# A change to a kernel

A Trainium2 kernel in raw Bass. Each change is traced through the code before it is run; then its result is given, and at the end why.

## The inputs

From the reference program:

~~~python
D_MODEL = 1024
BATCH = 1
SEQ = 512
DEPTH = 1
DEC_BATCH = 8
DEC_SEQ = 4
PAST_LEN = 4096
PAGE_SIZE = 128
N_META = 16
EPS = 1e-6
GDN_HEADS = 8
GDN_DK = 64
GDN_DV = 64
CONV_W = 4
GDN_CHUNK = 64
MLA_HEADS = 8
MLA_D_NOPE = 64
MLA_D_ROPE = 32
MLA_D_V = 64
Q_LORA = 384
KV_LORA = 256
ROPE_THETA = 10000.0
Q_BLOCK = 128
D_FF = 4 * D_MODEL
GDN_QK_W = GDN_HEADS * GDN_DK
GDN_V_W = GDN_HEADS * GDN_DV
CONV_CH = 2 * GDN_QK_W + GDN_V_W
MLA_V_W = MLA_HEADS * MLA_D_V
MIX_WIDTH = GDN_V_W + MLA_V_W
IN_SIZES = (CONV_CH, GDN_V_W, GDN_HEADS, GDN_HEADS, Q_LORA, KV_LORA, MLA_D_ROPE)
IN_COLS = CONV_CH + GDN_V_W + 2 * GDN_HEADS + Q_LORA + KV_LORA + MLA_D_ROPE
MLA_SCALE = (MLA_D_NOPE + MLA_D_ROPE) ** -0.5
kernel_name = 'hymba_gdn_mla_step'
_drawn_inputs = setup_inputs
def setup_inputs(seed: int = 0) -> dict:
    key = jax.random.key(seed)
    ks = jax.random.split(key, 24)
    f32 = jnp.float32
    n_pages = PAST_LEN // PAGE_SIZE
    n_used = DEC_BATCH * n_pages
    n_pool = (5 * n_used) // 4
    def nrm(k, shape, scale):
        return jax.random.normal(k, shape, f32) * scale
    def gain(k, shape):
        return 1.0 + 0.1 * jax.random.normal(k, shape, f32)
    page_table = jax.random.permutation(ks[6], n_pool)[:n_used].reshape(DEC_BATCH, n_pages).astype(jnp.int32)
    dt = jnp.exp(jax.random.uniform(ks[10], (DEPTH, GDN_HEADS), f32, math.log(1e-3), math.log(1e-1)))
    dt_bias = dt + jnp.log(-jnp.expm1(-dt))
    a_log = jnp.log(jax.random.uniform(ks[9], (DEPTH, GDN_HEADS), f32, 1.0, 16.0))
    return {
        'x_prompt': nrm(ks[0], (BATCH, SEQ, D_MODEL), 1.0),
        'x_sample': nrm(ks[1], (DEC_BATCH, DEC_SEQ, D_MODEL), 1.0),
        'cache_latent': nrm(ks[2], (DEPTH, n_pool, PAGE_SIZE, KV_LORA), 1.0),
        'cache_krope': nrm(ks[3], (DEPTH, n_pool, PAGE_SIZE, MLA_D_ROPE), 1.0),
        'state_conv': nrm(ks[4], (DEPTH, DEC_BATCH, CONV_W - 1, CONV_CH), 1.0),
        'state_ssm': nrm(ks[5], (DEPTH, DEC_BATCH, GDN_HEADS, GDN_DK, GDN_DV), GDN_DK ** -0.5),
        'page_table': page_table,
        'meta_tokens': nrm(ks[7], (N_META, D_MODEL), 1.0),
        'norm_mix_g': gain(ks[8], (DEPTH, D_MODEL)),
        'w_in': nrm(ks[11], (DEPTH, D_MODEL, IN_COLS), D_MODEL ** -0.5),
        'conv_w': nrm(ks[12], (DEPTH, CONV_W, CONV_CH), CONV_W ** -0.5),
        'a_log': a_log,
        'dt_bias': dt_bias,
        'gdn_norm_g': gain(ks[13], (DEPTH, GDN_DV)),
        'q_norm_g': gain(ks[14], (DEPTH, Q_LORA)),
        'w_q_b': nrm(ks[15], (DEPTH, Q_LORA, MLA_HEADS, MLA_D_NOPE + MLA_D_ROPE), Q_LORA ** -0.5),
        'kv_norm_g': gain(ks[16], (DEPTH, KV_LORA)),
        'w_kv_b': nrm(ks[17], (DEPTH, KV_LORA, MLA_HEADS, MLA_D_NOPE + MLA_D_V), KV_LORA ** -0.5),
        'w_out': nrm(ks[18], (DEPTH, MIX_WIDTH, D_MODEL), MIX_WIDTH ** -0.5),
        'norm_mlp_g': gain(ks[19], (DEPTH, D_MODEL)),
        'w_up': nrm(ks[20], (DEPTH, D_MODEL, D_FF), D_MODEL ** -0.5),
        'w_down': nrm(ks[21], (DEPTH, D_FF, D_MODEL), D_FF ** -0.5),
        'final_norm_g': gain(ks[22], (D_MODEL,)),
    }
def setup_inputs(seed=0):
    import zlib
    import numpy as np
    out = dict(_drawn_inputs(seed))
    spreads = {}
    factors = {'cache_latent': 3.067, 'cache_krope': 5.683, 'q_norm_g': 5.974}
    for name, (base, spread) in spreads.items():
        noise = np.random.default_rng([zlib.crc32(name.encode()), seed]).standard_normal(out[name].shape)
        drawn = base * np.exp(spread * noise) if base else spread * noise
        out[name] = jnp.asarray(drawn.astype(out[name].dtype))
    for name, factor in factors.items():
        out[name] = (out[name] * factor).astype(out[name].dtype)
    return out
~~~

## The kernel

This version passes the check below. Parts that the changes do not touch are left out, as marked.

~~~python
from contextlib import ExitStack
import numpy as np
import concourse.bass as bass
from concourse import mybir
F32 = mybir.dt.float32
F32R = mybir.dt.float32r
I32 = mybir.dt.int32
ALU = mybir.AluOpType
ACT = mybir.ActivationFunctionType
AX_ = mybir.AxisListType.X
P = 128
DM = 1024
DT = DM // P
# ... lines 14 to 16 left out
T = NP + NS
META = 16
SEQ = 512
HALVES = [(0, 288), (288, 272)]
# ... lines 21 to 30 left out
FF = 4096
# ... lines 32 to 35 left out
N_IN, N_OUT, N_FF = 11, 4, FF // DM
NW = N_IN + N_OUT + N_FF * 8
NEG = -1e30
def shape_constants():
# ... lines 40 to 43 left out
    c["ones"] = np.ones((P, P))
# ... lines 45 to 74 left out
    reset = np.ones(T)
# ... lines 76 to 81 left out
    at, where = 0, {}
# ... lines 83 to 86 left out
def steps_in_order(names):
    return {name: i + 1 for i, name in enumerate(names.split())}
VEC = {}
for _name, _n in (("g_mix", 8), ("g_mlp", 8), ("g_fin", 8), ("g_q", 3), ("g_kv", 2), ("conv_w", 48), ("g_gdn", 1),
# ... lines 91 to 93 left out
def build(nc, big_at, row_at, a):
# ... lines 95 to 102 left out
    def put(name, shape, dt, at):
        size = int(np.prod(shape[1:])) * 4
        assert at + size <= limit, (name, at + size, limit)
        return nc.alloc_sbuf_tensor_at(name, shape, dt, offset=at), at + (size + 31 & ~31)
    at = nc.sbuf_base + 31 & ~31
    nbig = sum(n for _, n in big_at.values())
    nrow = sum(n for _, n in row_at.values())
    HT, at = put("HT", [P, DT, T], F32, at)
    x_at = at
    XH, at = put("XH", [P, DT, T], F32R, at)
    XL, at = put("XL", [P, DT, T], F32R, at)
# ... lines 114 to 123 left out
    CST, at = put("CST", [P, nbig], F32, at)
    VECS, at = put("VECS", [P, NVEC], F32, at)
    tmp_at = at
    TMP, at = put("TMP", [P, 2, T], F32, at)
    RSTD, at = put("RSTD", [P, T], F32, at)
    EPST, at = put("EPST", [P, 1], F32, at)
    EPSC = EPST[:, 0:1]
    r0 = at
    KQT, r1 = put("KQT", [P, 8, T], F32, r0)
    MIXT, _ = put("MIXT", [P, DT, T], F32, r0)
    VBD, r2 = put("VBD", [P, PAIRS, NU, 2, CH], F32, r1)
    XN, _ = put("XN", [P, 5, DM], F32, r2)
    ZG, r3 = put("ZG", [P, PAIRS, T], F32, r2)
    LATT, at = put("LATT", [P, 2, T], F32, r3)
    KROPE, at = put("KROPE", [P, T], F32, at)
    spec_at = at
    SPEC, at = put("SPEC", [P, T], F32, at)
    CQ, at = put("CQ", [P, 3, T], F32, at)
# ... lines 142 to 148 left out
    CSN, at = put("CSN", [BS * 3, 12 * P], F32, at)
    CST3, at = put("CST3", [P, 12, BS * 3], F32, at)
    CONVO, _ = put("CONVO", [48, 12 * P], F32, raw_at)
    LNAT, _ = put("LNAT", [P, 5, KV + DR], F32, raw_at + DT * WC * 4)
    AB1C, at = put("AB1C", [P, 3, NU, CH], F32, r4)
    RL, at = put("RL", [P, 7, NU], F32, at)
    EGL, at = put("EGL", [P, PAIRS, NU], F32, at)
    EGLS, at = put("EGLS", [P, PAIRS, BS], F32, at)
# ... lines 157 to 162 left out
    AB2, at = put("AB2", [P, 2, P], F32, at)
    AB4, at = put("AB4", [P, 2, P], F32, at)
    B8, at = put("B8", [P, P], F32, at)
    P2, at = put("P2", [P, P], F32, at)
    P4, at = put("P4", [P, P], F32, at)
    YB, at = put("YB", [P, DK], F32, at)
    VNX, at = put("VNX", [P, PAIRS, DK], F32, at)
    VNC, at = put("VNC", [P, DK], F32, at)
    OS, at = put("OS", [P, DK], F32, at)
    SD, at = put("SD", [P, PAIRS, DK], F32, at)
    ST, at = put("ST", [P, PAIRS, DK], F32, at)
# ... lines 174 to 177 left out
    ROWS, at = put("ROWS", [H, nrow], F32, w_at)
    BROW, at = put("BROW", [H, 3, T], F32, at)
    RNR, at = put("RNR", [H, 2, T], F32, at)
    FR, at = put("FR", [H, T], F32, at)
    SCR, at = put("SCR", [H, 2, T], F32, at)
    assert at <= w_at + 4 * DT * WC * 4
    SS, at = put("SS", [P, PAIRS, BS, DK], F32, w_at)
    OR, at = put("OR", [P, NU + 1, DK], F32, at)
    W1, at = put("W1", [P, 4, DK], F32, at)
    W2, at = put("W2", [P, 4, PAIRS, DK], F32, at)
    RED, at = put("RED", [P, DK], F32, at)
# ... lines 189 to 192 left out
    VN, at = put("VN", [P, 5, H * 64], F32, r1)
    QRT, at = put("QRT", [P, T], F32, at)
# ... lines 195 to 200 left out
    SMX, at = put("SMX", [P, 3, 4], F32, at)
    KRN4, at = put("KRN4", [P, NS], F32, at)
    CNEW, at = put("CNEW", [NS, KV], F32, at)
    OLT, at = put("OLT", [P, 2, 2, P], F32, at)
    assert at <= r3
    WQ, at = put("WQ", [P, 3, H, P], F32, raw_at)
    WKB, at = put("WKB", [P, 2, H * DN], F32, at)
    assert at <= w_at
    WVB, at = put("WVB", [P, 2, H * 64], F32, gdn_end)
    PG, at = put("PG", [1, BS * NPAGE], I32, at)
    KRN, PE_, PTE = [], [], []
    at = r4
    for i in range(2):
        for name, held, shape in (("KRN", KRN, [P, 4, 4, DR]), ("PE", PE_, [P, 512]), ("PTE", PTE, [P, 4, P])):
            t, at = put(f"{name}{i}", shape, F32, at)
            held.append(t)
    ACC, at = put("ACC", [P, 2, KV], F32, at)
    SME, at = put("SME", [P, 2, 4], F32, at)
    ML, at = put("ML", [P, 2, 4], F32, at)
    assert at <= gdn_end
    QF, at = put("QF", [P, 2, 8, P], F32, spec_at)
    QRF, at = put("QRF", [P, 2, P], F32, at)
    assert at <= r4
    CN = [put(f"CN{i}", [P, 4, 4, KV + DR], F32, cn_at)[0] for i, cn_at in enumerate((w_at, x_at + 4 * 4 * (KV + DR) * 4, r1))]
    QH, at = put("QH", [P, 2, 9, P], F32R, x_at)
    QLO, at = put("QLO", [P, 2, 9, P], F32R, at)
    at = w_at + 4 * 4 * (KV + DR) * 4
    WKBT, _ = put("WKBT", [DN, H, KV], F32, at)
    CTH, CTL = [], []
    for i in range(4):
        if i == 3:
            assert at <= w_at + 4 * DT * WC * 4
            at = raw_at + 2048
        t, at = put(f"CTH{i}", [P, 512], F32R, at)
        CTH.append(t)
        t, at = put(f"CTL{i}", [P, 512], F32R, at)
# ... lines 237 to 244 stand in the diff
    YT, at = put("YT", [P, DT, T], F32, r1)
    YO = [None, None]
    YO[0], at = put("YO0", [P, DM], F32, at)
    YO[1], at = put("YO1", [P, DM], F32, at)
    STEPS = [(h, i) for h in range(H) for i in (4, 0, 3, 1, 2)]
    O_BANKS = (4, 5, 6, 7, 0)
    QTILES = [(0, META)] + [(META + P * i, P) for i in range(4)]
    KBLOCKS = [(META + P * i, P) for i in range(4)] + [(0, META)]
    with ctx:
        made = {}
        def sem(name):
            if name not in made:
                made[name] = ctx.enter_context(nc.semaphore(name))
            return made[name]
        def ps(name, shape, dt=F32):
            return ctx.enter_context(nc.psum_tensor(name, shape, dt))
        PS = ps("PS", [P, 8, 512])
        def cst(name, *dims):
            o, n = big_at[name]
            return CST[:, o:o + n]
        def vecs(name, k=0, rows=P):
            o, _ = VEC[name]
            return VECS[0:rows, o + k:o + k + 1]
        class Chain:
            def __init__(self, eng, name):
                self.eng, self.sem, self.n = eng, sem(name), 0
            def __call__(self, ins):
                self.n += 1
                ins.then_inc(self.sem, 1)
# ... lines 274 to 280 stand in the diff
        N_EV = [0]
        block = ctx.enter_context(nc.Block())
        @block.sync
        def _(sp):
            sp.dma_start(CST[:, :], a["big"]).then_inc(sem("cst_in"), 16)
            for i in range(5):
                n = min(P, T - P * i)
                sp.dma_start(XN[0:n, i, :], a["hin"][P * i:P * i + n, :]).then_inc(sem(f"x_in{i}"), 16)
            sp.dma_start(VECS[:, :], a["vec"]).then_inc(sem("vec_in"), 16)
            def load_weights(w):
                if w >= 2:
                    sp.wait_ge(sem("w_split"), w - 1)
                sp.dma_start(RAW[w % 2][:, :, :], a["w_stream"][w]).then_inc(sem(f"w_in{w % 2}"), 16)
            load_weights(0)
            sp.dma_start(CSN[:, :], a["cstate"]).then_inc(sem("cstate_in"), 16)
            for w in range(1, N_IN):
                load_weights(w)
            out = [0]
            def store(dst, src):
                sp.dma_start(dst, src).then_inc(sem("stored"), 16)
                out[0] += 16
            sp.wait_ge(sem("lat_rows"), 5)
            for i in range(5):
                n = min(P, NP - P * i)
                store(a["lat_p"][P * i:P * i + n, :], LNAT[0:n, i, 0:KV])
                store(a["kr_p"][P * i:P * i + n, :], LNAT[0:n, i, KV:KV + DR])
# ... lines 307 to 317 left out
            sp.wait_ge(sem("w_split"), N_IN)
            sp.wait_ge(sem("tile_done"), 22)
# ... lines 320 to 344 left out
            load_weights(N_IN)
# ... lines 346 to 350 left out
                    sp.wait_ge(sem("ce_pv"), 3 * it + s - 2)
                    load_step(it * 48 + 16 * s, s)
            sp.wait_ge(sem("ce_pv"), 13)
            load_step(15 * 16, 0)
            sp.wait_ge(sem("ce_pv"), 15)
            sp.wait_ge(sem("ct_used"), 16 * 9)
            for w in range(N_IN + 1, NW):
                load_weights(w)
            for i in range(5):
                sp.wait_ge(sem("y_rows"), 2 * (i + 1))
                dst, src = (a["y_p"][P * i:P * i + P, :], YO[i % 2][:, :]) if i < 4 else (a["y_s"], YO[0][0:NS, :])
                sp.dma_start(dst, src).then_inc(sem(f"y_stored{i % 2}"), 16)
            sp.wait_ge(sem("y_stored0"), 48)
            sp.wait_ge(sem("y_stored1"), 32)
            sp.wait_ge(sem("stored"), out[0])
        @block.tensor
        def _(pe):
            pe.wait_ge(sem("cst_in"), 16)
            for i in range(5):
                n = min(P, T - P * i)
                pe.wait_ge(sem(f"x_in{i}"), 16)
                for g in range(2):
                    k = 2 * i + g
                    if k >= 4:
                        pe.wait_ge(sem("xt_copied"), k - 3)
                    for d in range(4):
                        last = pe.transpose(PS[:, k % 4, P * d:P * d + n],
                                            XN[0:n, i, P * (4 * g + d):P * (4 * g + d + 1)], ident[0:n, 0:n])
                    last.then_inc(sem("xt_done"), 1)
            def sum_squares(name, tiles, banks=(4, 5)):
                for d in range(tiles):
                    pe.wait_ge(sem("squared"), SQ0[name] + d + 1)
                    for (c, n), b in zip(HALVES, banks):
                        last = pe.matmul(PS[:, b, 0:n], ones, TMP[:, d % 2, c:c + n], start=(d == 0),
                                         stop=(d == tiles - 1))
                    last.then_inc(sem("summed"), 1)
            def weight_tile(w, mt, moving, banks, ready=None):
                xh, xl = moving
                for k in range(DT):
                    if ready:
                        name, count = ready(k)
                        pe.wait_ge(sem(name), count)
                    wh = WH[w % 2][:, k, P * mt:P * mt + P]
                    wl = WL[w % 2][:, k, P * mt:P * mt + P]
                    for (c, n), b in zip(HALVES, banks):
                        pe.matmul(PS[:, b, 0:n], wh, xh[:, k, c:c + n], start=(k == 0), stop=False)
                        pe.matmul(PS[:, b, 0:n], wh, xl[:, k, c:c + n], start=False, stop=False)
                        last = pe.matmul(PS[:, b, 0:n], wl, xh[:, k, c:c + n], start=False, stop=(k == DT - 1))
                return last
            sum_squares("mix", DT)
            pe.wait_ge(sem("cstate_in"), 16)
            for m in range(12):
                last = pe.transpose(PS[:, 6, 24 * m:24 * m + 24], CSN[:, P * m:P * m + P], ident[0:24, 0:24])
            last.then_inc(sem("pe_step"), 1)
            for m in range(22):
                w = m // 2
                if m % 2 == 0:
                    pe.wait_ge(sem("w_split"), w + 1)
                if m == 0:
                    pe.wait_ge(sem("split"), DT)
                if m >= 2:
                    pe.wait_ge(sem("p_copied"), m - 1)
                b = 2 * (m % 2)
                last = weight_tile(w, m % 2, (XH, XL), (b, b + 1))
                last.then_inc(sem("tile_done"), 1)
            sum_squares("cq", 3)
            pe.wait_ge(sem("root"), ROOT["cq"])
            sum_squares("ckv", 2)
            pe.wait_ge(sem("lat_done"), 2)
            for i in range(5):
                n = min(P, T - P * i)
# ... lines 422 to 449 left out
            for m in range(8):
                pe.wait_ge(sem("squared"), SQ0["qk"] + m + 1)
                for (c, n), b in zip(HALVES, (4, 5) if m < 4 else (6, 7)):
                    last = pe.matmul(PS[0:H, b, 0:n], hind[:, m % 4, :], TMP[:, m % 2, c:c + n], start=(m % 4 == 0),
                                     stop=(m % 4 == 3))
                last.then_inc(sem("summed"), 1)
            pe.wait_ge(sem("dve_step"), DVE_STEP["rnr_done"])
            for i in range(8):
                if i >= 2:
                    pe.wait_ge(sem("bd_done"), i - 1)
                for (c, n), b in zip(HALVES, (4, 5) if i % 2 == 0 else (6, 7)):
# ... lines 461 to 463 left out
            for i, src in enumerate((BROW[:, 1, :], RNR[:, 1, :], FR[:, :], RNR[:, 0, :])):
# ... lines 465 to 468 left out
                for (c, n), b in zip(HALVES, (2 * i, 2 * i + 1)):
# ... lines 470 to 578 left out
            def gdn_transposes(banks):
                for b in banks:
# ... lines 581 to 585 left out
            for h in range(H):
# ... lines 587 to 592 left out
                for (c, n), b in zip(HALVES, (2 * (h % 2), 2 * (h % 2) + 1)):
# ... lines 594 to 601 left out
            for h in range(H):
                if h >= 2:
                    pe.wait_ge(sem("k_copied"), h - 1)
                for (c, n), b in zip(HALVES, (4 + 2 * (h % 2), 5 + 2 * (h % 2))):
# ... lines 606 to 722 left out
                        last = pe.matmul(PS[32 * b:32 * b + 32, 6, 0:KV], PTE[n % 2][:, j, 32 * b:32 * b + 32],
                                         CN[n % 3][:, b, j, 0:KV], start=(j == 0), stop=(j == 3))
                last.then_inc(sem("ce_pv"), 1)
            for n in range(17):
                if n < 16:
                    pe.wait_ge(sem(f"cn_in{n % 3}"), 256 * (n // 3 + 1))
                for u in range(12):
                    if n < 16 and u < 9:
                        cache_transposes(n, u)
                    if n >= 1 and u == 4:
                        cache_p(n - 1)
                    if n < 16 and u >= 3:
                        cache_scores(n, u - 3)
                    if n >= 1 and u == 6:
                        cache_values(n - 1)
            for g in range(2):
                pe.wait_ge(sem("acc_scaled"), g + 1)
                for c in range(2):
                    last = pe.transpose(PS[:, 0, P * (2 * c + g):P * (2 * c + g) + P], ACC[:, g, P * c:P * c + P], ident)
            last.then_inc(sem("pe_step"), 1)
            pe.wait_ge(sem("act_step"), ACT_STEP["ol_copied"])
            for h in range(H):
                for c in range(2):
                    rhs = OLT[:, c, :, :].rearrange("p g (b h t) -> p g b h t", b=4, h=H)[:, :, :, h, :]
                    last = pe.matmul(PS[64 * (h % 2):64 * (h % 2) + 64, 1, NS * (h // 2):NS * (h // 2) + NS],
                                     WVB[:, c, 64 * h:64 * h + 64], rhs, start=(c == 0), stop=(c == 1))
# ... lines 749 to 758 stand in the diff
                    g = tile[0]
                    if g >= 26:
                        reader, count = tile_reader(g - 4)
                        pe.wait_ge(sem(reader), count)
                    b = 2 * (j % 4)
                    weight_tile(w, j % 2, moving, (b, b + 1), ready if j == 0 else None)\
                        .then_inc(sem("tile_done"), 1)
# ... lines 766 to 777 stand in the diff
                c, n = (META + P * i, P) if i < 4 else (NP, NS)
                pe.wait_ge(sem("normed"), NORM0["fin"] + DT)
                for h in range(2):
                    k = 2 * i + h
                    if k >= 4:
                        pe.wait_ge(sem("y_rows"), k - 3)
                    for d in range(4):
                        last = pe.transpose(PS[0:n, k % 4, P * d:P * d + P], YT[:, 4 * h + d, c:c + n], ident)
                    last.then_inc(sem("y_t"), 1)
        @block.scalar
        def _(act):
            link = Chain(act, "act_chain")
            for k in range(10):
                i, g = k // 2, k % 2
                n = min(P, T - P * i)
                act.wait_ge(sem("xt_done"), k + 1)
                src = PS[:, k % 4, :].rearrange("p (d n) -> p d n", d=4)[:, :, 0:n]
                act.activation(HT[:, 4 * g:4 * g + 4, P * i:P * i + n], src, ACT.Copy).then_inc(sem("xt_copied"), 1)
            act.wait_ge(sem("xt_copied"), 10)
            def squares(name, tile, tiles):
                for d in range(tiles):
                    if d >= 2:
                        act.wait_ge(sem("summed"), SQ0[name] + d - 1)
                    act.activation(TMP[:, d % 2, :], tile(d), ACT.Square).then_inc(sem("squared"), 1)
            def root(name, tiles, width, banks=(4, 5)):
                act.wait_ge(sem("summed"), SQ0[name] + tiles)
                for (c, n), b in zip(HALVES, banks):
                    last = act.activation(RSTD[:, c:c + n], PS[:, b, 0:n], ACT.Sqrt, scale=1.0 / width, bias=EPSC)
                last.then_inc(sem("root"), 1)
            def split_high(name, d):
                act.wait_ge(sem("normed"), NORM0[name] + d + 1)
                act.activation(XH[:, d, :], TMP[:, d % 2, :], ACT.Copy).then_inc(sem("high"), 1)
            def weights_high(w):
                act.wait_ge(sem(f"w_in{w % 2}"), 16 * (w // 2 + 1))
                if w >= 2:
                    act.wait_ge(sem("tile_done"), 2 * (w - 1))
                act.activation(WH[w % 2][:, :, :], RAW[w % 2][:, :, :], ACT.Copy).then_inc(sem("w_high"), 1)
            act.wait_ge(sem("eps_set"), 1)
            squares("mix", lambda d: HT[:, d, :], DT)
            root("mix", DT, DM)
            weights_high(0)
            act.wait_ge(sem("pe_step"), PE_STEP["cstate_t"])
            act.activation(CST3[:, :, :], PS[:, 6, 0:288].rearrange("p (m k) -> p m k", m=12),
                           ACT.Copy).then_inc(sem("act_step"), 1)
            act.wait_ge(sem("act_step"), ACT_STEP["cstate_copied"])
            for d in range(DT):
                split_high("mix", d)
# ... lines 825 to 836 left out
            for m in range(22):
                if m % 2 == 0 and m // 2 + 1 < N_IN:
                    weights_high(m // 2 + 1)
                act.wait_ge(sem("tile_done"), m + 1)
                b = 2 * (m % 2)
                if m < 12:
# ... lines 843 to 845 left out
                    act.activation(x[:, 3:291], PS[:, b, 0:288], ACT.Copy)
                    act.activation(x[:, 291:3 + NP], PS[:, b + 1, 0:240], ACT.Copy)
                    samples = x[:, 3 + NP:].rearrange("p (b k) -> p b k", b=BS)
                    act.activation(samples[:, :, 3:7],
                                   PS[:, b + 1, 240:272].rearrange("p (b k) -> p b k", b=BS), ACT.Copy)
                    act.activation(samples[:, :, 0:3], CST3[:, m, :].rearrange("p (b k) -> p b k", b=BS), ACT.Copy)
                    act.activation(TAIL[:, m, :], PS[:, b + 1, 224:272], ACT.Copy).then_inc(sem("p_copied"), 1)
# ... lines 853 to 859 left out
                elif m < 19:
                    dst, f = CQ[:, m - 16, :], ACT.Copy
                elif m < 21:
                    dst, f = LATT[:, m - 19, :], ACT.Copy
                else:
                    dst, f = SPEC[:, :], ACT.Copy
                for (c, n), h in zip(HALVES, (b, b + 1)):
# ... lines 867 to 869 left out
            squares("cq", lambda d: CQ[:, d, :], 3)
            root("cq", 3, QL)
            squares("ckv", lambda d: LATT[:, d, :], 2)
            act.wait_ge(sem("cq_norm"), 3)
            root("ckv", 2, KV)
            for i in range(5):
                n = min(P, T - P * i)
                act.wait_ge(sem("lat_t"), i + 1)
                act.activation(LNAT[0:n, i, :], PS[0:n, 6 + i % 2, 0:KV + DR], ACT.Copy).then_inc(sem("lat_rows"), 1)
            for g in range(3):
                act.wait_ge(sem("conv_t"), g + 1)
                act.activation(CONVO[:, 512 * g:512 * g + 512], PS[0:48, g, :], ACT.Copy).then_inc(sem("conv_rows"), 1)
            scr = SCR[:, 0, :]
            act.wait_ge(sem("tile_done"), 22)
            link(act.activation(BROW[:, 0, :], SPEC[64:64 + H, :], ACT.Sigmoid))
            link(act.activation(scr, SPEC[96:96 + H, :], ACT.Copy))
            act.activation(scr, scr, ACT.Identity, bias=vecs("dt_bias", 0, H)).then_inc(sem("act_step"), 1)
            act.wait_ge(sem("dve_step"), DVE_STEP["a_abs"])
            link(act.activation(SCR[:, 1, :], SCR[:, 1, :], ACT.Exp, scale=-1.0))
            link(act.activation(VECS[0:H, VEC["a_log"][0]:VEC["a_log"][0] + 1], vecs("a_log", 0, H), ACT.Exp))
            act.activation(SCR[:, 1, :], SCR[:, 1, :], ACT.Ln, bias=1.0).then_inc(sem("act_step"), 1)
            act.wait_ge(sem("pe_step"), PE_STEP["rl_mm"])
            act.activation(RL[:, 0:3, :], PS[:, 3, 0:3 * NU].rearrange("p (x u) -> p x u", x=3),
                           ACT.Copy).then_inc(sem("act_step"), 1)
# ... lines 894 to 901 left out
            squares("qk", lambda d: KQT[:, d, :], 8)
            for i in range(2):
                act.wait_ge(sem("summed"), SQ0["qk"] + 4 + 4 * i)
                for (c, n), b in zip(HALVES, (4, 5) if i == 0 else (6, 7)):
# ... lines 906 to 908 left out
            act.activation(GW[:, :, :, :], GW[:, :, :, :], ACT.Exp, scale=-1.0).then_inc(sem("act_step"), 1)
            def copy_ab2(u):
# ... lines 911 to 913 left out
                act.activation(AB2[:, :, :], PS[:, 0, 0:2 * P].rearrange("p (x n) -> p x n", x=2),
                               ACT.Copy).then_inc(sem("ab2_copied"), 1)
            def copy_ab4(u):
# ... lines 917 to 919 left out
                act.activation(AB4[:, :, :], PS[:, 2, 0:2 * P].rearrange("p (x n) -> p x n", x=2),
                               ACT.Copy).then_inc(sem("ab4_copied"), 1)
            def copy_b8(u):
# ... lines 923 to 925 left out
                act.activation(B8[:, :], PS[:, 2, 0:P], ACT.Copy).then_inc(sem("b8_copied"), 1)
            def copy_kv(u):
# ... lines 928 to 930 left out
                act.activation(KDX[u % 2][:, :], PS[:, 3, 0:P], ACT.Copy, scale=RL[:, 5, u:u + 1])
                act.activation(VB[u % 2][:, :], PS[:, 3, P:P + DK], ACT.Copy,
                               scale=RL[:, 0, u:u + 1]).then_inc(sem("kv_copied"), 1)
            def scale_qs(u):
                act.wait_ge(sem("qs_mm"), u + 1)
                act.activation(OS[:, :], PS[:, 7, 0:DK], ACT.Copy, scale=RL[:, 3, u:u + 1]).then_inc(sem("os_done"), 1)
# ... lines 937 to 948 left out
            act.activation(ORQ[:, :, :], OR[:, 0:NU, :], ACT.Square).then_inc(sem("act_step"), 1)
            act.wait_ge(sem("dve_step"), DVE_STEP["or_sum"])
            act.activation(RL[:, 0, :], RL[:, 0, :], ACT.Sqrt, scale=1.0 / DK, bias=EPSC).then_inc(sem("act_step"), 1)
            for h in range(H):
                act.wait_ge(sem("q_mm"), h + 1)
                for (c, n), b in zip(HALVES, (2 * (h % 2), 2 * (h % 2) + 1)):
                    last = act.activation(QT[0:DN, h, c:c + n], PS[0:DN, b, 0:n], ACT.Copy)
                last.then_inc(sem("q_copied"), 1)
            for h in range(H):
                act.wait_ge(sem("k_mm"), h + 1)
                for (c, n), b in zip(HALVES, (4 + 2 * (h % 2), 5 + 2 * (h % 2))):
                    act.activation(KT[0:DN, h, c:c + n], PS[0:DN, b, 0:n], ACT.Copy)
                act.activation(KT[DN:DN + DR, h, :], KROPE[0:DR, :], ACT.Copy).then_inc(sem("k_copied"), 1)
            for i, (k0, n) in enumerate(KBLOCKS):
                act.wait_ge(sem("v_nat"), i + 1)
                act.activation(VN[0:n, i, :], PS[0:n, i % 4, :], ACT.Copy).then_inc(sem("v_copied"), 1)
            act.wait_ge(sem("pe_step"), PE_STEP["cnew_t"])
            act.activation(CNEW[:, :], PS[0:NS, 5, 0:KV], ACT.Copy).then_inc(sem("act_step"), 1)
            for b in range(4):
                last = act.activation(KRN4[32 * b:32 * b + 32, :], KROPE[0:DR, NP:T], ACT.Copy)
            last.then_inc(sem("act_step"), 1)
            def exps(n):
# ... lines 971 to 977 left out
                act.activation(PR[n % 2][0:nq, 0:META + P * i], src[0:nq, 512 - META:512 + P * i], ACT.Exp,
                               bias=sx[:, 1:2], scale=SCALE, accum_out=sx[:, 2:3]).then_inc(sem("exp_done"), 1)
            def copy_pt(n):
# ... lines 981 to 985 left out
                if i:
                    act.activation(PT[n % 2][:, 0:i, 0:nq],
                                   PS[:, 6, 0:P * i].rearrange("p (k q) -> p k q", q=P)[:, :, 0:nq], ACT.Copy)
                act.activation(PT[n % 2][0:META, 4, 0:nq], PS[0:META, 7, 0:nq], ACT.Copy).then_inc(sem("pt_copied"), 1)
# ... lines 990 to 996 left out
            act.activation(QH[:, :, 0:8, :], QF[:, :, :, :], ACT.Copy)
            act.activation(QH[:, :, 8, :], QRF[:, :, :], ACT.Copy).then_inc(sem("act_step"), 1)
            for g in range(2):
                act.wait_ge(sem("new_max"), g + 1)
                act.activation(PE_[0][:, 0:NS], PS[:, 7, 0:NS], ACT.Exp, bias=ML[:, g, 3:4], scale=SCALE,
                               accum_out=ML[:, g, 1:2]).then_inc(sem("new_exp"), 1)
                act.wait_ge(sem("new_pt"), g + 1)
                act.activation(PTE[0][0:NS, 0, :], PS[0:NS, 5, 0:P], ACT.Copy).then_inc(sem("new_ptc"), 1)
            def cache_high(n, u):
# ... lines 1006 to 1009 left out
                act.activation(CTH[x % 4][:, :], PS[:, CT_BANKS[x % 4], :], ACT.Copy).then_inc(sem("ct_high"), 1)
            def cache_exp(n):
# ... lines 1012 to 1014 left out
                s = SME[:, n % 2, :]
                act.activation(s[:, 3:4], s[:, 0:1], ACT.Exp, scale=SCALE)
                act.activation(PE_[n % 2][:, :], PS[:, 3 + n % 2, :], ACT.Exp, bias=s[:, 1:2], scale=SCALE,
                               accum_out=s[:, 2:3]).then_inc(sem("ce_exp"), 1)
            for n in range(17):
                if n >= 1:
                    cache_exp(n - 1)
                for u in range(9):
                    if n < 16:
                        cache_high(n, u)
                    if n >= 1 and u == 4:
                        act.wait_ge(sem("ce_pt"), n)
                        if n >= 3:
                            act.wait_ge(sem("ce_pv"), n - 2)
                        act.activation(PTE[(n - 1) % 2][:, :, :], PS[:, 5, :].rearrange("p (j q) -> p j q", j=4),
                                       ACT.Copy).then_inc(sem("ce_ptc"), 1)
            act.wait_ge(sem("pe_step"), PE_STEP["ol_t"])
            act.activation(OLT[:, :, :, :], PS[:, 0, :].rearrange("p (c g q) -> p c g q", c=2, g=2),
                           ACT.Copy).then_inc(sem("act_step"), 1)
            act.wait_ge(sem("pe_step"), PE_STEP["os_mm"])
            act.activation(MIXT[:, PAIRS:DT, NP:T], PS[:, 1, 0:4 * NS].rearrange("p (x t) -> p x t", x=PAIRS),
                           ACT.Copy).then_inc(sem("act_step"), 1)
            act.wait_ge(sem("act_step"), ACT_STEP["os_copied"])
            for d in range(DT):
                act.activation(XH[:, d, :], MIXT[:, d, :], ACT.Copy).then_inc(sem("high"), 1)
                if d in (1, 3):
# ... lines 1041 to 1069 stand in the diff
                    a_high(g, j)
                for j in range(4):
                    if w + 4 + j + 2 < NW:
                        weights_high(w + 4 + j + 2)
            act.wait_ge(sem("res_added"), DT * (N_FF + 1))
            squares("fin", lambda d: HT[:, d, :], DT)
            root("fin", DT, DM)
            for k in range(10):
                n = P if k < 8 else NS
                act.wait_ge(sem("y_t"), k + 1)
                if k >= 4 and k % 2 == 0:
                    act.wait_ge(sem(f"y_stored{k // 2 % 2}"), 16 * (k // 4))
                act.activation(YO[k // 2 % 2][0:n, 512 * (k % 2):512 * (k % 2) + 512], PS[0:n, k % 4, :],
                               ACT.Copy).then_inc(sem("y_rows"), 1)
        @block.vector
        def _(dve):
            link = Chain(dve, "dve_chain")
            dve.memset(EPSC, EPS).then_inc(sem("eps_set"), 1)
            dve.memset(XP[0][:, 0:3], 0.0)
            link(dve.memset(XP[1][:, 0:3], 0.0))
            def low(out, full, high):
                return dve.tensor_tensor(out, full, high.bitcast(F32), ALU.subtract)
            def weights_low(w):
                dve.wait_ge(sem("w_high"), w + 1)
                low(WL[w % 2][:, :, :], RAW[w % 2][:, :, :], WH[w % 2][:, :, :]).then_inc(sem("w_split"), 1)
            def invert(name):
                dve.wait_ge(sem("root"), ROOT[name])
                dve.reciprocal(RSTD[:, :], RSTD[:, :]).then_inc(sem("rstd"), 1)
                dve.wait_ge(sem("rstd"), ROOT[name])
            def normalise_and_split(name, gain):
                def lows(d):
                    dve.wait_ge(sem("high"), HALF0[name] + d + 1)
                    low(XL[:, d, :], TMP[:, d % 2, :], XH[:, d, :]).then_inc(sem("split"), 1)
                for d in range(DT):
                    if d >= 2:
                        lows(d - 2)
                        dve.wait_ge(sem("split"), HALF0[name] + d - 1)
                    dve.scalar_tensor_tensor(TMP[:, d % 2, :], HT[:, d, :], vecs(gain, d), RSTD[:, :], ALU.mult,
                                             ALU.mult).then_inc(sem("normed"), 1)
                for d in (DT - 2, DT - 1):
                    lows(d)
            dve.wait_ge(sem("vec_in"), 16)
            invert("mix")
            normalise_and_split("mix", "g_mix")
            weights_low(0)
            for m in range(22):
                if m % 2 == 0 and m // 2 + 1 < N_IN:
                    weights_low(m // 2 + 1)
# ... lines 1118 to 1124 left out
                for j in range(4):
                    w = vecs("conv_w", 4 * m + j)
# ... lines 1127 to 1142 left out
            for d in range(3):
                dve.scalar_tensor_tensor(CQ[:, d, :], CQ[:, d, :], vecs("g_q", d), RSTD[:, :], ALU.mult,
                                         ALU.mult).then_inc(sem("cq_norm"), 1)
            invert("ckv")
            for d in range(2):
                dve.scalar_tensor_tensor(LATT[:, d, :], LATT[:, d, :], vecs("g_kv", d), RSTD[:, :], ALU.mult,
# ... lines 1149 to 1156 left out
            link(dve.tensor_scalar(x, x, vecs("a_log", 0, H), -1.0, ALU.mult, ALU.mult))
# ... lines 1158 to 1167 left out
            dve.tensor_tensor(RL[:, 5, :], RL[:, 2, :], RL[:, 1, :], ALU.subtract).then_inc(sem("dve_step"), 1)
# ... lines 1169 to 1177 left out
            for i in range(8):
                dve.wait_ge(sem("rn_spread"), i + 1)
                dst = KBD if i < 4 else QBD
                for par in range(2):
                    rows = slice(64 * par, 64 * par + 64)
                    for (c, n), b in zip(HALVES, (4, 5) if i % 2 == 0 else (6, 7)):
# ... lines 1184 to 1189 left out
            def halves(i):
                for (c, n), b in zip(HALVES, (2 * i, 2 * i + 1)):
# ... lines 1192 to 1195 left out
            dve.wait_ge(sem("summed"), SQ0["qk"] + 8)
            for us, f in halves(0):
                last = dve.tensor_tensor(GW[:, 0, us, :], f, by_row(1, us), ALU.subtract)
# ... lines 1199 to 1347 left out
            for h in range(H):
# ... lines 1349 to 1351 left out
                for (c, n), b in zip(HALVES, (2 * (h % 2), 2 * (h % 2) + 1)):
# ... lines 1353 to 1429 left out
            def cache_max(n):
# ... lines 1431 to 1434 left out
                link(dve.tensor_tensor(s[:, 0:1], ML[:, g, 0:1], s[:, 1:2], ALU.subtract))
                link(dve.tensor_copy(ML[:, g, 0:1], s[:, 1:2]))
                dve.tensor_scalar(s[:, 1:2], s[:, 1:2], -SCALE, None, ALU.mult).then_inc(sem("ce_max"), 1)
            def accumulate(n):
                g, s = n // 8, SME[:, n % 2, :]
                dve.wait_ge(sem("ce_pv"), n + 1)
                link(dve.scalar_tensor_tensor(ML[:, g, 1:2], ML[:, g, 1:2], s[:, 3:4], s[:, 2:3], ALU.mult, ALU.add))
                dve.scalar_tensor_tensor(ACC[:, g, :], ACC[:, g, :], s[:, 3:4], PS[:, 6, 0:KV], ALU.mult,
                                         ALU.add).then_inc(sem("acc_done"), 1)
                dve.wait_ge(sem("acc_done"), n + 1)
            for n in range(17):
                if n >= 1:
                    cache_max(n - 1)
                for u in range(9):
                    if n < 16:
                        cache_low(n, u)
                if n >= 1:
                    accumulate(n - 1)
            for g in range(2):
                link(dve.reciprocal(ML[:, g, 2:3], ML[:, g, 1:2]))
                dve.tensor_scalar(ACC[:, g, :], ACC[:, g, :], ML[:, g, 2:3], None,
                                  ALU.mult).then_inc(sem("acc_scaled"), 1)
            for d in range(DT):
                dve.wait_ge(sem("high"), HALF0["out"] + d + 1)
                low(XL[:, d, :], MIXT[:, d, :], XH[:, d, :]).then_inc(sem("split"), 1)
                if d in (1, 3):
                    weights_low(N_IN + d // 2)
            def add_residual(t, j):
                dve.wait_ge(sem("tile_done"), t + 1)
# ... lines 1464 to 1486 stand in the diff
                    x = 8 * g + j
                    dve.wait_ge(sem("a_high"), x + 1)
                    low(AL[:, j, :], AR[j % 2][:, :], AH[:, j, :]).then_inc(sem("a_split"), 1)
                for j in range(DT):
                    add_residual(22 + 8 + 16 * g + 8 + j, j)
                    if j % 2 == 1 and w + 4 + j // 2 + 2 < NW:
                        weights_low(w + 4 + j // 2 + 2)
            invert("fin")
            for d in range(DT):
                dve.scalar_tensor_tensor(YT[:, d, :], HT[:, d, :], vecs("g_fin", d), RSTD[:, :], ALU.mult,
                                         ALU.mult).then_inc(sem("normed"), 1)
        @block.gpsimd
        def _(pool):
            pool.memset(VBD[:, :, :, :, :], 0.0).then_inc(sem("vbd_zero"), 1)
            pool.wait_ge(sem("tile_done"), 22)
            pool.memset(KBD[:, :, :, :, :], 0.0).then_inc(sem("bd_zero"), 1)
            pool.memset(QBD[:, :, :, :, :], 0.0).then_inc(sem("bd_zero"), 1)
            pool.wait_ge(sem("p_copied"), 22)
            pool.tensor_scalar(ZG[:, :, :], ZG[:, :, :], vecs("g_gdn"), None, ALU.mult).then_inc(sem("gain_in"), 1)
            pool.wait_ge(sem("compact"), 3)
            def own_parts(u):
                if u >= 2:
                    pool.wait_ge(sem("a_mm"), u - 1)
                    pool.wait_ge(sem("p2_mm"), u - 1)
                pool.tensor_tensor(ATX[u % 2][:, :].rearrange("p (h t) -> p h t", h=H),
                                   AB1C[:, 2, u, :].unsqueeze(1).broadcast_to([P, H, CH]),
# ... lines 1513 to 1534 left out
def laid_out(x_prompt, x_sample, cache_latent, cache_krope, state_conv, state_ssm, page_table, meta_tokens,
# ... lines 1536 to 1544 left out
    zero = np.zeros((DM, 24), w.dtype)
# ... lines 1546 to 1549 left out
    for g in range(N_FF):
        stream += [chunks(w_up[0][:, g * DM:(g + 1) * DM]), chunks(w_down[0][g * DM:(g + 1) * DM])]
# ... lines 1552 to 1559 left out
    return {
        "hin": np.concatenate([meta_tokens, x_prompt[0], x_sample.reshape(NS, DM)]),
# ... lines 1562 to 1571 left out
OUTS = [("y_p", (SEQ, DM)), ("y_s", (NS, DM)), ("lat_p", (NP, KV)), ("kr_p", (NP, DR)), ("conv_p", (3, 12 * P)),
        ("ssm_p", (PAIRS, 2, DK, DK)), ("lat_s", (NS, KV)), ("kr_s", (NS, DR)), ("conv_s", (BS, 3, 12 * P)),
        ("ssm_s", (BS, PAIRS, 2, DK, DK))]
SHAPES = [(1, SEQ, DM), (BS, TS, DM), (1, 1, NP, KV), (1, 1, NP, DR), (1, 1, 3, 12 * P), (1, 1, H, DK, DK),
          (1, BS, TS, KV), (1, BS, TS, DR), (1, BS, 3, 12 * P), (1, BS, H, DK, DK)]
def kernel(**inputs):
# ... lines 1578 to 1590 left out
    return tuple(r.results[0]["out_" + k].reshape(s) for (k, _), s in zip(OUTS, SHAPES))
~~~

## The check

Each version is built for the chip and then run in the instruction-level simulator with its race detector on. The run must end, and the outputs must be finite and agree with the reference within bounds. A version can fail by a data race, a semaphore race, a deadlock, NaN or inf, wrong values, a read of memory that it has not written, or a refusal by the build. The simulator fills memory that was never written with NaN and refuses most reads of bytes that still belong to an earlier tile. The race detector takes semaphore waits and drains, with what follows from them, as order. Queue order serves between TensorE's matmuls and transposes, except in the row-tile case below; on another engine it does not order a compute instruction's write after an earlier compute instruction's read, whatever the distance. It also counts as data races, when nothing orders them, two engines on one PSUM bank and 32-partition quadrant, reads included; two matmuls from different row tiles of one tiling mode into one bank and quadrant; and two Pool instructions in which different Q7 cores both read or both write the same 16 partitions, the cores being counted from each operand's start partition. A wait on an engine's compute instruction covers its earlier compute instructions. Most reads of SBUF or PSUM bytes last written under another tensor's name are refused, padding included.

## Change 1, to the kernel above

~~~diff
--- before.py
+++ after.py
@@ -237,8 +237,9 @@
         CTL.append(t)
     assert at <= raw_at + DT * WC * 4
     CT_BANKS = (0, 1, 2, 7)
-    AH, at = put("AH", [P, DT, T], F32R, r1)
-    AL, at = put("AL", [P, DT, T], F32R, at)
+    NH, at = put("NH", [P, DT, T], F32R, r1)
+    NL, at = put("NL", [P, DT, T], F32R, at)
+    AH, AL = XH, XL
     AR = [None, None]
     AR[0], at = put("AR0", [P, T], F32, at)
     AR[1], at = put("AR1", [P, T], F32, at)
@@ -274,7 +275,7 @@
                 self.eng.wait_ge(self.sem, self.n)
         SQ0 = {"mix": 0, "cq": 8, "ckv": 11, "qk": 13, "mlp": 21, "fin": 29}
         ROOT = {"mix": 1, "cq": 2, "ckv": 3, "mlp": 4, "fin": 5}
-        NORM0 = {"mix": 0, "mlp": 8, "fin": 16}
+        NORM0 = {"mix": 0, "fin": 8}
         HALF0 = {"mix": 0, "out": 8, "mlp": 16}
         ident, ones = cst("ident"), cst("ones")
         headmask = cst("headmask")
@@ -749,10 +750,12 @@
             last.then_inc(sem("pe_step"), 1)
             def tile_reader(g):
                 product, j = divmod(g - 22, DT)
-                return ("relu_done" if product % 2 else "res_added"), DT * (product // 2) + j + 1
+                return ("a_scaled" if product % 2 else "res_added"), DT * (product // 2) + j + 1
             tile = [22]
-            def big_product(w0, moving, ready):
+            def big_product(w0, moving, ready, between=None):
                 for j in range(DT):
+                    if between and j:
+                        between(j)
                     w = w0 + j // 2
                     if j % 2 == 0:
                         pe.wait_ge(sem("w_split"), w + 1)
@@ -766,12 +769,16 @@
                     tile[0] += 1
             pe.wait_ge(sem("act_step"), ACT_STEP["os_copied"])
             big_product(N_IN, (XH, XL), lambda k: ("split", HALF0["out"] + k + 1))
-            sum_squares("mlp", DT, (4, 5))
+            def norm_sums(j):
+                if j == 1:
+                    pe.wait_ge(sem("res_added"), 7)
+                    sum_squares("mlp", DT, (4, 5))
+                if j == 2:
+                    pe.wait_ge(sem("root"), ROOT["mlp"])
             for g in range(N_FF):
                 w = N_IN + N_OUT + 8 * g
-                if g == 0:
-                    pe.wait_ge(sem("root"), ROOT["mlp"])
-                big_product(w, (XH, XL), (lambda k: ("split", HALF0["mlp"] + k + 1)) if g == 0 else None)
+                big_product(w, (NH, NL), (lambda k: ("split", HALF0["mlp"] + k + 1)) if g == 0 else None,
+                            norm_sums if g == 0 else None)
                 big_product(w + 4, (AH, AL), lambda k, g=g: ("a_split", 8 * g + k + 1))
             sum_squares("fin", DT, (4, 5))
             for i in range(5):
@@ -1041,29 +1048,25 @@
                     weights_high(N_IN + d // 2)
             for w in (2, 3):
                 weights_high(N_IN + w)
-            act.wait_ge(sem("res_added"), DT)
-            squares("mlp", lambda d: HT[:, d, :], DT)
+            for d in range(DT):
+                act.wait_ge(sem("res_added"), d + 1)
+                act.activation(NH[:, d, :], HT[:, d, :], ACT.Copy, scale=vecs("g_mlp", d)).then_inc(sem("high"), 1)
+                if d >= 2:
+                    act.wait_ge(sem("summed"), SQ0["mlp"] + d - 1)
+                act.activation(TMP[:, d % 2, :], HT[:, d, :], ACT.Square).then_inc(sem("squared"), 1)
+                if d == 3:
+                    weights_high(N_IN + 4)
+                if d == 5:
+                    weights_high(N_IN + 5)
             root("mlp", DT, DM)
-            weights_high(N_IN + 4)
-            weights_high(N_IN + 5)
-            for d in range(DT):
-                split_high("mlp", d)
-            def relu(g, j):
-                t = 22 + 8 + 16 * g + j
-                act.wait_ge(sem("tile_done"), t + 1)
-                x = 8 * g + j
-                if x >= 2:
-                    act.wait_ge(sem("a_split"), x - 1)
-                for (c, n), b in zip(HALVES, (2 * (j % 4), 2 * (j % 4) + 1)):
-                    last = act.activation(AR[j % 2][:, c:c + n], PS[:, b, 0:n], ACT.Relu)
-                last.then_inc(sem("relu_done"), 1)
             def a_high(g, j):
+                act.wait_ge(sem("a_scaled"), 8 * g + j + 1)
+                act.activation(AR[j % 2][:, :], AR[j % 2][:, :], ACT.Square).then_inc(sem("a_squared"), 1)
                 act.wait_ge(sem("a_squared"), 8 * g + j + 1)
                 act.activation(AH[:, j, :], AR[j % 2][:, :], ACT.Copy).then_inc(sem("a_high"), 1)
             for g in range(N_FF):
                 w = N_IN + N_OUT + 8 * g
                 for j in range(DT):
-                    relu(g, j)
                     if j % 2 == 1:
                         if w + j // 2 + 2 < NW:
                             weights_high(w + j // 2 + 2)
@@ -1464,23 +1467,33 @@
                 for (c, n), b in zip(HALVES, (2 * (j % 4), 2 * (j % 4) + 1)):
                     last = dve.tensor_tensor(HT[:, j, c:c + n], HT[:, j, c:c + n], PS[:, b, 0:n], ALU.add)
                 last.then_inc(sem("res_added"), 1)
+            def split_residual(d):
+                dve.wait_ge(sem("high"), HALF0["mlp"] + d + 1)
+                dve.scalar_tensor_tensor(NL[:, d, :], HT[:, d, :], vecs("g_mlp", d), NH[:, d, :].bitcast(F32), ALU.mult,
+                                         ALU.subtract).then_inc(sem("split"), 1)
             for j in range(DT):
                 add_residual(22 + j, j)
+                if j >= 1:
+                    split_residual(j - 1)
                 if j in (1, 3):
                     weights_low(N_IN + 2 + j // 2)
+                if j in (5, 7):
+                    weights_low(N_IN + 4 + j // 6)
+            split_residual(DT - 1)
             invert("mlp")
-            weights_low(N_IN + 4)
-            weights_low(N_IN + 5)
-            normalise_and_split("mlp", "g_mlp")
-            def square(g, j):
+            def relu(g, j):
                 x = 8 * g + j
-                dve.wait_ge(sem("relu_done"), x + 1)
-                dve.tensor_tensor(AR[j % 2][:, :], AR[j % 2][:, :], AR[j % 2][:, :],
-                                  ALU.mult).then_inc(sem("a_squared"), 1)
+                dve.wait_ge(sem("tile_done"), 22 + 8 + 16 * g + j + 1)
+                if x >= 2:
+                    dve.wait_ge(sem("a_split"), x - 1)
+                for (c, n), b in zip(HALVES, (2 * (j % 4), 2 * (j % 4) + 1)):
+                    last = dve.scalar_tensor_tensor(AR[j % 2][:, c:c + n], PS[:, b, 0:n], 0.0, RSTD[:, c:c + n],
+                                                    ALU.max, ALU.mult)
+                last.then_inc(sem("a_scaled"), 1)
             for g in range(N_FF):
                 w = N_IN + N_OUT + 8 * g
                 for j in range(DT):
-                    square(g, j)
+                    relu(g, j)
                     if j % 2 == 1:
                         if w + j // 2 + 2 < NW:
                             weights_low(w + j // 2 + 2)
~~~

### Trace

1. Hunks in diff order.
 - Buffers: `NH`, `NL` take `r1` and the following bytes, and `AH, AL = XH, XL`. `AR0`, `AR1` keep their offsets.
 - `NORM0` loses "mlp", and "fin" becomes 8.
 - PE: `tile_reader` names `a_scaled` for odd products, and `big_product` gains `between`, called only for nonzero `j`.
 - PE: `sum_squares("mlp")` moves from before the up product to `norm_sums(1)`, on banks 4 and 5. The wait on `root` moves to `norm_sums(2)`.
 - ACT: one loop over `d` now writes `NH` (`high`) and `TMP` (`squared`). It waits on `res_added` and `summed`, with `weights_high(15)` at `d == 3` and `weights_high(16)` at `d == 5`. `relu` goes, and squaring moves into `a_high`.
 - DVE: `split_residual` writes `NL` (`split`), `weights_low(15)` and `weights_low(16)` move to `j` 5 and 7, and `relu` reads PSUM and `RSTD` and writes `AR` (`a_scaled`).

2. Space. `NH` and `NL` have the shapes and start of the former `AH` and `AL`, and the new `AH` and `AL` are aliases. There is no growth.

3. Does writing `AH` into `XH` overtake the out product? `a_high(0,0)` waits for `a_scaled` 1. DVE gives that only after `tile_done` 22+8+0+0+1 = 31, while the out product is tiles 22 to 29 (counts 23 to 30). For g=1, j=0 the count is 47, after down tiles 38 to 45 (counts 39 to 46). Last, g=3, j=7: count 22+8+48+7+1 = 86, after every down tile of g=2. The alias is ordered.

4. Operands. `act.activation(NH[:, d, :], HT[:, d, :], ACT.Copy, scale=vecs("g_mlp", d))` has a `[P,1]` scale, legal on ScalarE. The DVE `relu` has one PSUM tensor input, `PS[:, b, 0:n]`, with `RSTD` in SBUF, so the limit of one PSUM tensor input is kept. It computes max(p, 0)·rstd. Since rstd is positive this equals relu(p·rstd), and the square follows on ACT. The algebra holds.

5. `split_residual(d)` computes HT·g − NH. It waits for `high` at 16+d+1. ACT gives that after `res_added` d+1, so the DVE write of `HT[:, d, :]` is complete. "mix" and "out" give `high` 16 increments, which matches `HALF0["mlp"] = 16`.

6. PSUM banks in the up product. Tile 30 (j=0) uses banks 0 and 1, after `tile_reader(26)` = `res_added` 5. The sums use banks 4 and 5, last read for out tile j=6, and `wait_ge(sem("res_added"), 7)` covers that. Tile 32 (j=2) reuses banks 4 and 5 after `root` 4. Tile 34 waits on `tile_reader(30)` = `a_scaled` 1. The banks are consistent.

7. The order in which progress is possible now has to be run by hand. `summed` before this phase is 8 + 3 + 2 + 8 = 21, matching `SQ0["mlp"] = 21`. On PE the only "mlp" increments come from `norm_sums(1)`. That call stands behind `if between and j`, so j=0 runs completely before it.
 PE at j=0 has w = N_IN + N_OUT = 15 and executes `pe.wait_ge(sem("w_split"), w + 1)`, that is `w_split` >= 16.

8. Who raises `w_split` to 16? It is the DVE's `weights_low(15)`, which waits for `w_high` >= 16. ACT's `weights_high` calls for 11 to 14 bring `w_high` to 15. The sixteenth is `weights_high(N_IN + 4)` at `d == 3` of the new loop.
 ACT trips:
 - d=0: `res_added` 1, `NH[0]`, `high` 17, then a square.
 - d=1: `res_added` 2, `NH[1]`, `high` 18, then a square.
 - d=2: `res_added` 3, `NH[2]`, `high` 19, then `act.wait_ge(sem("summed"), SQ0["mlp"] + d - 1)`, that is `summed` >= 22.
 The value is 21, so ACT stops before d=3.

9. Can anything else raise `summed` to 22? PE does it in `sum_squares("mlp")`, behind tile j=0. That tile is behind `w_split` 16, which needs ACT at d=3. The cycle is PE (`w_split` 16) to DVE (`w_high` 16) to ACT (`summed` 22) to PE. "fin" sums come later still.

10. Would the weights alone be the obstacle? The readiness waits close a second cycle. Tile j=0 calls `ready(k)` for k 0 to 7, with `split` 17 to 24. `split` 20 needs `split_residual(3)`, which needs `high` 20, which ACT gives at d=3 only. So even with `w_split` already at 16, PE would stop at k=3 while ACT waits on `summed` 22. Both cycles hold whatever the timing.

11. Where does DVE stop? `add_residual(22+j, j)` runs for j=0, 1, 2, 3. After j=3, `split_residual(2)` needs `high` 19, which is present. `weights_low(13)` at j=1 and `weights_low(14)` at j=3 need `w_high` 14 and 15, which are present. At j=4, `add_residual` gives `res_added` 5, then `split_residual(3)` waits for `high` 20, which never comes. PE's out product is unharmed: tiles up to 29 need `res_added` only from older banks. No out tile reads the results of banks 0 to 7 of its own product beyond `tile_reader(g - 4)`: tile 29 needs `tile_reader(25)`, product 0, j=3, so `res_added` 4, which is given.
 PE therefore really arrives at tile 30, and all three engines stand still. SP waits on `w_split` or `y_rows` and adds nothing.

12. Might an earlier fault come first? `NH` is written at `r1` after `res_added` 1. This follows `tile_done` 23, which follows the last reads of `CN[2]` and `OLT` by PE (`os_mm`, before the out product). `NL` writes by DVE stand behind the same count. Other tensors in that region have their last uses in lines left out, so a missed reader there cannot be excluded. Nothing printed shows one. `TMP[:, d % 2, :]` for d=0 and 1 is written by ACT, and its last readers under that name, the "qk" sums, lie behind many waits.
 `normed` for "fin" is only reached later; its base 8 matches eight increments from "mix".

13. Weighing. Aliases, banks, operands and algebra close. The fault that holds on every schedule is the cycle of steps 8 to 10. ACT's third square needs a sum that PE issues only after up tile 0, and that tile needs weight block 15 and all eight splits, both behind ACT's d=3 trip. The forecast is that the run stops, with ACT held at `summed` 22, DVE at `high` 20 and PE at `w_split` 16.

Verdict before the run: it deadlocks (chance of passing: 2 in 100).

### Result

The version deadlocked.

~~~text
DeadlockException: Deadlock detected!
simulate(): machine quiescent with 20 timeline(s) still parked — deadlock:
  core 0 I-13157: parked on SemWait { wait: SyncWait { sync_type: semaphore, id: 140, ant_name: Some("summed"), wait_mode: sem_ge_imm, wait_value: Some(22), wait_reg: None }, receive_overhead_ns: 8 }
  core 0 I-16011: parked on SemWait { wait: SyncWait { sync_type: semaphore, id: 217, ant_name: Some("high"), wait_mode: sem_ge_imm, wait_value: Some(20), wait_reg: None }, receive_overhead_ns: 7 }
[cut]
~~~

## Trying a fix

Steps 8 to 11 found this: the first parked wait is ACT's third square, `summed` 22, and the second is DVE's `split_residual(3)`, `high` 20. The list is cut there. One repair is to issue every `NH` copy and blocks 15 and 16 before ACT waits on `summed`.

~~~diff
--- before.py
+++ after.py
@@ -1052,11 +1052,9 @@
                 act.wait_ge(sem("res_added"), d + 1)
                 act.activation(NH[:, d, :], HT[:, d, :], ACT.Copy, scale=vecs("g_mlp", d)).then_inc(sem("high"), 1)
-                if d >= 2:
-                    act.wait_ge(sem("summed"), SQ0["mlp"] + d - 1)
-                act.activation(TMP[:, d % 2, :], HT[:, d, :], ACT.Square).then_inc(sem("squared"), 1)
                 if d == 3:
                     weights_high(N_IN + 4)
                 if d == 5:
                     weights_high(N_IN + 5)
+            squares("mlp", lambda d: HT[:, d, :], DT)
             root("mlp", DT, DM)
             def a_high(g, j):
~~~

ACT now reaches `high` 24 and `w_high` 17 on `res_added`, `tile_done` and loaded weights alone, so up tile 0 can finish. PE then sums while ACT squares; `squared` and `summed` still run from 21 to 29. The remaining risk is a hidden reader of the `r1` bytes, now overwritten during the out product, or a race in the `AH` alias. The printed waits order both, so passing is likely. Chance of passing: 85 in 100.

The patched version passed the check.

The pass confirms that ACT no longer stops ahead of up tile 0; the patched version was not run on a chip. The patch cures the fault and gives up starting the squares while residual tiles are still arriving. Block 16 belongs in the list although up tile 0 reads only block 15: DVE's `weights_low(16)` at `j == 7` waits for `w_high` 17 and stands ahead of `split_residual(DT - 1)`, whose `split` 24 that tile waits for. "The printed waits order both" guesses at left-out readers of `r1`.

## Why change 1 failed

The rule comes from the code: in a cycle, each wait needs an increment that is queued behind another wait of the same cycle. Before the change, `sum_squares("mlp", DT, (4, 5))` stood ahead of the up product, and ACT's squares stood ahead of `weights_high(N_IN + 4)`, so no sum depended on an up tile. A chip would hang too (not run), since the Trainium skill's page on debugging hangs names unsatisfiable semaphore waits as a cause.

The trace in hindsight. The forecast before the run was right. Steps 7 and 8 decided it, step 10 added the second cycle through `split`, and step 11 placed DVE; both printed waits agree. Step 11 leaves open which wait holds SP. The `load_weights` loop comes first, and `load_weights(17)` waits for `w_split` 16, so `y_rows` is never reached. Step 12 rested on left-out lines for earlier users of the `r1` bytes; the patched version's pass, with `NH` still there, speaks against a fault in that version.

To carry over. When a change moves a producer (here PE's norm sums) behind another tile, list every count that tile waits for and check that none of them depends, directly or through another engine, on an increment queued behind a wait on the moved sums. A two-slot buffer such as `TMP` makes that wait fall at the third trip, inside the loop that also feeds the tile.
